# Two-layer hybrid decoder with attention, S5 and convolution mixing, cross-attention, FFNs

A Trainium2 kernel in Tile, and a series of changes to it. Each change is traced through the code, then its result is given.

For each of two layers the kernel runs `ffn`, `mixer`, `cross` and a second `ffn` over 256 tokens, held as two tiles `x[0]` and `x[1]` of 128 tokens by 1,024 features. `Weights` streams weight halves into six `raw` slots by the sync queue, and splits each one into a high and a low tile of `p4`, so that `mm3` forms a product from three matmuls accumulated in a PSUM bank. Activations are transposed by the tensor engine in `emit_T` and read back through `xs`, whose column index names a token chunk and a feature chunk. Side work runs from `tick`: generators in `gens`, one step of each per tick, and task lists in `lanes` and the `fill` lists, these paced by the time estimates of `Pace`. Instructions are emitted in code order under `tc.manual_schedule()`, while the framework derives the semaphore waits for data from the tiles that each instruction reads and writes, and gives slots of `p4`, `p2`, `raw` and `psum` at the first write.

## The inputs

The reference program's inputs, by name, type and shape:

~~~text
x: float32 [1, 256, 1024]
mem: float32 [1, 256, 1024]
ffn1_w_in: float32 [2, 1024, 5632]
ffn1_w_out: float32 [2, 2816, 1024]
ffn1_ln_g: float32 [2, 1024]
ffn1_ln_b: float32 [2, 1024]
mix_w_in: float32 [2, 1024, 7936]
swa_sinks: float32 [2, 8]
swa_proj: float32 [2, 512, 1024]
s5_a_re: float32 [2, 32, 64]
s5_a_im: float32 [2, 32, 64]
s5_log_step: float32 [2, 32]
s5_b_re: float32 [2, 32, 64, 16]
s5_b_im: float32 [2, 32, 64, 16]
s5_c_re: float32 [2, 32, 16, 64]
s5_c_im: float32 [2, 32, 16, 64]
s5_d: float32 [2, 512]
s5_glu_w: float32 [2, 512, 512]
s5_glu_b: float32 [2, 512]
s5_proj: float32 [2, 512, 1024]
conv_w: float32 [2, 31, 512]
conv_b: float32 [2, 512]
conv_ln_g: float32 [2, 512]
conv_ln_b: float32 [2, 512]
conv_proj: float32 [2, 512, 1024]
diff_lq1: float32 [2, 64]
diff_lk1: float32 [2, 64]
diff_lq2: float32 [2, 64]
diff_lk2: float32 [2, 64]
diff_norm_g: float32 [2, 128]
diff_proj: float32 [2, 512, 1024]
mix_w_out: float32 [2, 1024, 1024]
mix_ln_g: float32 [2, 1024]
mix_ln_b: float32 [2, 1024]
mem_ln_g: float32 [1024]
mem_ln_b: float32 [1024]
cross_wq: float32 [2, 1024, 512]
cross_wkv: float32 [2, 1024, 1024]
cross_wo: float32 [2, 512, 1024]
cross_ln_g: float32 [2, 1024]
cross_ln_b: float32 [2, 1024]
ffn2_w_in: float32 [2, 1024, 5632]
ffn2_w_out: float32 [2, 2816, 1024]
ffn2_ln_g: float32 [2, 1024]
ffn2_ln_b: float32 [2, 1024]
~~~

## The kernel

This version passes the check below. Parts that the changes do not touch are left out, as marked.

~~~python
import math
from contextlib import ExitStack
import concourse.bass as bass
import concourse.tile as tile
from concourse import mybir
from concourse._compat import with_exitstack
F32 = mybir.dt.float32
F32R = mybir.dt.float32r
I32 = mybir.dt.int32
BF16 = mybir.dt.bfloat16
AF = mybir.ActivationFunctionType
ALU = mybir.AluOpType
AX = mybir.AxisListType
P = 128
D = 1024
SEQ = 256
DEPTH = 2
FFN = 2816
ALPHA = (2.0 * DEPTH) ** 0.25
EPS = 1e-5
NEG = -1e30
GELU_C = math.sqrt(2.0 / math.pi)
C_AQ, C_AK, C_DQ, C_DK, C_DV, C_SU, C_CU, C_GL = 0, 512, 768, 1280, 1792, 2304, 2816, 3840
NRAW = 6
CAP_FFN = 10
CAP_MIX = 6
CAP_MIX_END = 9
N4 = 36
N2 = 11
POOL_CONV = (3,)
SLIP = 0.0
FILL = 5.0
class Half:
    def __init__(self, hi, lo, n):
        self.h = hi.rearrange("p (k n) -> p k n", n=n)
        self.l = lo.rearrange("p (k n) -> p k n", n=n)
class Weights:
    def __init__(self, nc, V, S, raw_pool, new_tile, units):
        self.V, self.S = V, S
        self.nc, self.raw_pool, self.new_tile, self.units = nc, raw_pool, new_tile, units
        self.n_dma = self.n_split = self.n_taken = self.n_freed = 0
        self.raw, self.ready = {}, {}
        self.cap = CAP_FFN
        self.hold = False
    def _dma(self):
        u, h = divmod(self.n_dma, 2)
        key, ap, k, n = self.units[u]
        t = self.raw_pool.tile([P, 1024], F32, tag="raw", name="raw")
        k //= 2
        if key == "aq":
            d = t.rearrange("p (k r g d) -> p k r g d", k=k, r=4, g=2)
            for kc in range(k):
                for g in range(2):
                    self.nc.sync.dma_start(out=d[:, kc, :, g], in_=ap[:, h * k + kc, g * 256:(g + 1) * 256].rearrange("p (r d) -> p r d", d=64))
        else:
            self.nc.sync.dma_start(out=t.rearrange("p (k n) -> p k n", n=n), in_=ap[:, h * k:(h + 1) * k])
        self.raw[self.n_dma] = t
        self.n_dma += 1
    def _split(self):
        i = self.n_split
        while self.n_dma <= i:
            self._dma()
        src = self.raw.pop(i)
        hi, lo = self.new_tile(F32R), self.new_tile(F32R)
        self.S.copy(out=hi, in_=src)
        self.V.tensor_tensor(out=lo, in0=src, in1=hi.bitcast(F32), op=ALU.subtract)
        self.ready[i] = Half(hi, lo, self.units[i // 2][3])
        self.n_split += 1
    def pump(self, n=1):
        while n > 0 and not self.hold and self.n_split < 2 * len(self.units) and self.n_split - self.n_freed < self.cap:
            self._split()
            n -= 1
        while self.n_dma < 2 * len(self.units) and self.n_dma - NRAW + 1 <= self.n_split:
            self._dma()
    def take(self, key):
        i = self.n_taken
        if i >= self.n_split:
            self._split()
        self.pump()
        assert self.units[i // 2][0] == key, (self.units[i // 2][0], key)
        self.n_taken += 1
        return self.ready.pop(i)
    def free(self, n=1):
        self.n_freed += n
        self.pump()
class Pace:
    COST = {"pe": (0.0, 0.00042), "dve": (0.07, 0.00104), "act": (0.03, 0.00093), "pool": (0.1, 0.0022)}
    AHEAD = 6.0
    def __init__(self):
        self.t = dict.fromkeys(self.COST, 0.0)
        self.ready = {}
        self.last = 0.0
    def wrap(self, eng, name):
        return Paced(self, eng, name)
# ... lines 95 to 111 left out
    def parts(self, x):
        size = 1 + sum((n - 1) * abs(st) for st, n in list(x.ap)[1:])
        o = x.offset % max(1, list(x.ap)[0][0])
        return [(x.tensor.name, i) for i in range(o // 128, (o + size - 1) // 128 + 1)]
class Paced:
    def __init__(self, pace, eng, name):
        self.pace, self.eng, self.name = pace, eng, name
    def __getattr__(self, op):
        f = getattr(self.eng, op)
        def emit(*a, **k):
            aps = [x for x in list(a) + [v for n, v in k.items() if n not in ("out", "accum_out")] if hasattr(x, "tensor")]
            out = k["out"] if "out" in k else aps.pop(0)
            if "dma" not in op:
                self.pace.issue(self.name, op, out, aps, "accum_out" in k)
            return f(*a, **k)
        return emit
@with_exitstack
def hybrid_decoder_kernel(ctx: ExitStack, tc: tile.TileContext, io, dbg=None, depth=DEPTH):
    nc = tc.nc
    V, S, G, T = nc.vector, nc.scalar, nc.gpsimd, nc.tensor
    out = io["out"]
    if dbg and "_pe" in dbg:
        T = dbg["_pe"](T)
    pace = Pace()
    est = pace.t
    T, V, S, G = (pace.wrap(e, n) for e, n in ((T, "pe"), (V, "dve"), (S, "act"), (G, "pool")))
    def mark(name):
        if dbg and "_mark" in dbg:
            dbg["_mark"](name)
    const = ctx.enter_context(tc.tile_pool(name="const", bufs=1))
    raw_pool = ctx.enter_context(tc.tile_pool(name="raw", bufs=NRAW))
    p4 = ctx.enter_context(tc.tile_pool(name="p4", bufs=N4))
    p2 = ctx.enter_context(tc.tile_pool(name="p2", bufs=N2))
    small = ctx.enter_context(tc.tile_pool(name="small", bufs=16))
    psum = ctx.enter_context(tc.tile_pool(name="psum", bufs=8, space=bass.MemoryType.PSUM))
    dram = ctx.enter_context(tc.tile_pool(name="dram", bufs=1, space=bass.MemoryType.DRAM))
    ctx.enter_context(tc.manual_schedule())
    def ps():
        return psum.tile([P, 512], F32, tag="b", name="b")
    def t4(dt=F32):
        return p4.tile([P, 1024], dt, tag="s4", name="s4")
    def t2(dt=F32):
        return p2.tile([P, 512], dt, tag="s2", name="s2")
    def sm(n=16):
        return small.tile([P, 32], F32, tag="sm", name="sm")[:, 0:n]
    def dump(name, ap):
        if dbg is not None and name in dbg:
            nc.sync.dma_start(out=dbg[name], in_=ap)
    def mm3(o, lh, ll, rh, rl, start, stop, skip=False):
        T.matmul(o, lh, rh, start=start, stop=False, skip_group_check=skip)
        T.matmul(o, lh, rl, start=False, stop=False, skip_group_check=skip)
        T.matmul(o, ll, rh, start=False, stop=stop, skip_group_check=skip)
    def mm(o, lhsT, rhs, start=True, stop=True, skip=False):
        T.matmul(o, lhsT, rhs, start=start, stop=stop, skip_group_check=skip)
    def tt(eng, o, a, b, op):
        eng.tensor_tensor(out=o, in0=a, in1=b, op=op)
    def stt(o, a, s, b, op0, op1):
        V.scalar_tensor_tensor(out=o, in0=a, scalar=s, in1=b, op0=op0, op1=op1)
    def ts(eng, o, a, s1, s2, op0, op1):
        eng.tensor_scalar(out=o, in0=a, scalar1=s1, scalar2=s2, op0=op0, op1=op1)
    def w_cols(key, ap, c0):
        rows = ap.shape[0]
        return [(key, ap[r:r + 512, c0:c0 + 512].rearrange("(k p) n -> p k n", p=P), 4, 512) for r in range(0, rows, 512)]
    def w_256(key, ap, c0):
        return [(key, ap[:, c0:c0 + 256].rearrange("(k p) n -> p k n", p=P), 8, 256)]
    def w_rows(key, ap, r0):
        return [(key, ap[r0:r0 + 256, :].rearrange("(k p) n -> p k n", p=P), 2, 1024)]
# ... lines 179 to 189 left out
    MIX_ORDER = (3, 0, 1, "swa_proj", "glu", "diff_proj", "s5_proj", 2, "conv_proj")
    units = []
    for l in range(depth):
# ... lines 193 to 198 left out
        for it in MIX_ORDER:
            if isinstance(it, int):
                for h in range(1 if it == 3 else 0, 2):
                    units += w_cols("gl", wi, C_GL + it * D + h * 512)
            elif it == "glu":
                units += w_cols("glu", io["s5_glu_w"][l], 0)
            else:
                for h in range(2):
                    units += w_cols(it, io[it][l], h * 512)
        for h in range(2):
            units += w_cols("mix_out", io["mix_w_out"][l], h * 512)
        units += w_cols("kv", io["cross_wkv"][l], 0) + w_cols("wq", io["cross_wq"][l], 0) + w_cols("kv", io["cross_wkv"][l], 512)
        for h in range(2):
            units += w_cols("wo", io["cross_wo"][l], h * 512)
        units += ffn_units(io["ffn2_w_in"][l], io["ffn2_w_out"][l])
    W = Weights(nc, V, S, raw_pool, t4, units)
    x_in = io["x"].rearrange("b (c p) d -> b c p d", p=P)
    m_in = io["mem"].rearrange("b (c p) d -> b c p d", p=P)
    x = [t4(), t4()]
    nc.sync.dma_start(out=x[0], in_=x_in[0, 0])
    for _ in range(3):
        W._dma()
    nc.sync.dma_start(out=x[1], in_=x_in[0, 1])
    W.pump(0)
    iota = t4()
    ident = const.tile([P, P], F32, name="ident")
    G.iota(iota[:, 0:P], pattern=[[1, P]], base=0, channel_multiplier=-1, allow_small_or_imprecise_dtypes=True)
    G.tensor_scalar(out=ident, in0=iota[:, 0:P], scalar1=0.0, scalar2=1.0, op0=ALU.is_equal, op1=ALU.mult)
    mhalf = const.tile([P, 8], F32, name="mhalf")
    G.memset(mhalf, -0.5)
    def bcast_rows(dst, row):
        nc.sync.dma_start(out=dst, in_=row.partition_broadcast(P))
    def transpose_blocks(src, nb):
        b = ps()
        for i in range(nb):
            T.transpose(b[:, i * P:(i + 1) * P], src[:, i * P:(i + 1) * P], ident)
        return b
    def split_psum(b, hi, lo, scale=None):
        if scale is None:
            S.copy(out=hi, in_=b)
            tt(V, lo, b, hi.bitcast(F32), ALU.subtract)
        else:
            S.activation(out=hi, in_=b, func=AF.Copy if isinstance(scale, float) else AF.Identity, scale=scale)
            stt(lo, b, scale, hi.bitcast(F32), ALU.mult, ALU.subtract)
    def new_T():
        return [[t4(F32R), t4(F32R)], [t4(F32R), t4(F32R)]]
    def emit_T(xc, xT, c, halves=(0, 1)):
        for h in halves:
            b = transpose_blocks(xc[:, h * 512:(h + 1) * 512], 4)
            split_psum(b, *(xT[s][h][:, c * 512:(c + 1) * 512] for s in range(2)))
    def xs(xT, s, kc, c=None):
        t, k = xT[s][kc // 4], kc % 4
        if len(xT) == 3:
            t = t[:, k * SEQ:(k + 1) * SEQ]
            return t if c is None else t[:, c * P:(c + 1) * P]
        if c is None:
            return t.rearrange("p (c k t) -> p k c t", c=2, k=4)[:, k]
        return t[:, c * 512 + k * P:c * 512 + (k + 1) * P]
    def rstd(r, var, eps):
        n = r.shape[1]
        V.tensor_scalar(out=r, in0=var, scalar1=eps, scalar2=None, op0=ALU.add)
        tt(G, r, r, mhalf[:, 0:n], ALU.pow)
    class Norm:
        def __init__(self, z, g, b, eps):
            self.z, self.g, self.b, self.eps = z, g, b, eps
            self.st, self.mv, self.r = sm(12), sm(2), sm(1)
        def half(self, h, bank=None, f=None):
            s = slice(h * 512, (h + 1) * 512)
            if bank is not None:
                stt(self.z[:, s], bank, f, self.z[:, s], ALU.mult, ALU.add)
            V.bn_stats(out=self.st[:, h * 6:(h + 1) * 6], in_=self.z[:, s])
        def scale(self):
            V.bn_aggr(out=self.mv, in_=self.st)
            V.tensor_scalar(out=self.r, in0=self.mv[:, 1:2], scalar1=self.eps, scalar2=None, op0=ALU.add)
            tt(G, self.r, self.r, mhalf[:, 0:1], ALU.pow)
        def apply(self, h):
            s = slice(h * 512, (h + 1) * 512)
            stt(self.z[:, s], self.z[:, s], self.mv[:, 0:1], self.g[:, s], ALU.subtract, ALU.mult)
            stt(self.z[:, s], self.z[:, s], self.r, self.b[:, s], ALU.mult, ALU.add)
        def finish(self, pump):
            self.scale()
            if pump:
                W.pump()
            self.apply(0)
            self.apply(1)
    def block_norm(xc, g, b):
        return Norm(xc, g, b, EPS / (ALPHA * ALPHA))
    def load_ln(g_row, b_row):
        g, b = t4(), t4()
        bcast_rows(g, g_row)
        bcast_rows(b, b_row)
        return g, b
    lanes, ready = {}, {}
    gens, fill, pfill = [], [], []
    clock = [0]
    def lane(name, tasks):
        lanes[name] = list(tasks)
    def run_task(name, q):
        _, key, f = q.pop(0)
        pace.last = 0.0
        wait = f() or 0.0
        ready[name, key] = pace.last + 0.2 + wait
    def tick():
        clock[0] += 1
        W.pump()
        for g in list(gens):
            if next(g, None) is None:
                gens.remove(g)
        for name, q in lanes.items():
            if q and q[0][0] <= clock[0] and ready.get((name, q[0][1]), 0.0) <= est["pe"] + SLIP:
                run_task(name, q)
        while fill and est["dve"] < est["pe"] + FILL:
            fill.pop(0)()
        while pfill and est["pool"] < est["pe"] + FILL:
            pfill.pop(0)()
    def ensure(name):
        q = lanes.get(name, [])
        while q:
            run_task(name, q)
    def prod_tok(keys, xT, nk, before_c1=None, done=None):
        hv = {}
        banks = [[None, None] for _ in keys]
        for c in range(2):
            for i, key in enumerate(keys):
                b = ps()
                for kc in range(nk):
                    if before_c1 and c == 0 and i == len(keys) - 1 and kc in (nk - 5, nk - 2):
                        before_c1((0,) if kc == nk - 5 else (1,))
                    if c == 0 and kc % 2 == 0:
                        hv[i, kc // 2] = W.take(key)
                    w = hv[i, kc // 2]
                    if before_c1 and c == 0 and i == 0:
                        mm(b, xs(xT, 0, kc, c), w.h[:, kc % 2], kc == 0, False)
                        mm(b, xs(xT, 0, kc, c), w.l[:, kc % 2], False, False)
                        if kc == nk - 1:
                            for k in range(nk):
                                mm(b, xs(xT, 1, k, c), hv[i, k // 2].h[:, k % 2], False, k == nk - 1)
                    else:
                        mm3(b, xs(xT, 0, kc, c), xs(xT, 1, kc, c), w.h[:, kc % 2], w.l[:, kc % 2], kc == 0, kc == nk - 1)
                    if c == 1 and kc % 2 == 1:
                        W.free()
                    if kc % 4 == 3:
                        tick()
                banks[i][c] = b
                if done:
                    done(i, c, b)
        return banks
# ... lines 346 to 359 left out
    def ffn(xT, x, ln, before_c1, after_start=None, res=None, cap_end=CAP_FFN):
# ... lines 361 to 387 left out
        def step_mid(bk):
            t, hi, lo = t2(), t2(F32R), t2(F32R)
            S.activation(out=t, in_=bk[0], func=AF.Tanh, scale=0.5)
            stt(t, t, 1.0, bk[0], ALU.add, ALU.mult)
            tt(V, t, t, bk[1], ALU.mult)
            S.copy(out=hi, in_=t)
            tt(V, lo, t, hi.bitcast(F32), ALU.subtract)
            return hi.rearrange("p (f t) -> p f t", t=SEQ), lo.rearrange("p (f t) -> p f t", t=SEQ)
        n_f = FFN // P
        done = [[0, 0], [0, 0]]
        acc = None
        def out_mm(w, gT, f, c, h):
            mm3(acc[c][h], gT[0][:, f, c * P:(c + 1) * P], gT[1][:, f, c * P:(c + 1) * P],
                w.h[:, 0, h * 512:(h + 1) * 512], w.l[:, 0, h * 512:(h + 1) * 512], done[c][h] == 0, done[c][h] == n_f - 1)
            done[c][h] += 1
        def step_out(gT, nf):
            for f in range(nf):
                w = W.take("out")
                for c in range(2):
                    for h in range(2):
                        out_mm(w, gT, f, c, h)
                W.free()
                tick()
        g0 = (t4(F32R).rearrange("p (f t) -> p f t", t=SEQ), t4(F32R).rearrange("p (f t) -> p f t", t=SEQ))
        def start_T():
            for c in range(2):
                b = transpose_blocks(th[c], 4)
                split_psum(b.rearrange("p (f t) -> p f t", t=P), g0[0][:, :, c * P:(c + 1) * P], g0[1][:, :, c * P:(c + 1) * P])
        bk = step_in(start_T)
        cur = step_mid(bk)
        acc = [[ps(), ps()], [ps(), ps()]]
        step_out(g0, 4)
        pend = [cur]
        for s in range(3, 11):
            pend.append(step_mid(step_in()))
            if s < 9:
                step_out(pend.pop(0), 2)
            if s == 9:
                w_ln = load_ln(*ln)
        ws = [(W.take("out"), W.take("out")) for _ in pend]
        W.cap = cap_end
        for c in range(2):
            nm = block_norm(x[c], *w_ln)
            if c == 0:
                for h in range(2):
                    for (w2, gT), f in ((x_, f) for x_ in list(zip(ws, pend))[:-1] for f in range(2)):
                        out_mm(w2[f], gT, f, c, h)
                    if h == 0:
                        tick()
            for h in range(2):
                for i, (w2, gT) in enumerate(zip(ws, pend)):
                    if c == 0 and i < len(ws) - 1:
                        continue
                    for f in range(2):
                        if c == 1 and h == 1 and f == 1 and i > 0 and res is not False:
                            emit_T(x[0], res, 0, (i - 1,))
                        out_mm(w2[f], gT, f, c, h)
                nm.half(h, acc[c][h], 0.25 / ALPHA)
                if c == 0 or h == 0:
                    tick()
            if c == 1:
                W.free(6)
            nm.finish(c == 1)
            if c == 0 and res is None:
                res = new_T()
        W.cap = CAP_FFN
        return x, res
    memD = [[dram.tile([P, 1024], F32, name=f"memT{s}{h}") for h in range(2)] for s in range(2)]
    def mem_norm():
        W.cap = CAP_FFN - 2
        g, b = load_ln(io["mem_ln_g"], io["mem_ln_b"])
        mem = [t4(), t4()]
        for c in range(2):
            nc.sync.dma_start(out=mem[c], in_=m_in[0, c])
        for _ in range(3):
            yield 1
        for c in range(2):
            mt = mem[c]
            nm = Norm(mt, g, b, EPS)
            nm.half(0)
            nm.half(1)
            nm.scale()
            yield 1
            for h in range(2):
                nm.apply(h)
                yield 1
            yield 1
            for h in range(2):
                bk = transpose_blocks(mt[:, h * 512:(h + 1) * 512], 4)
                hi, lo = t2(F32R), t2(F32R)
                split_psum(bk, hi, lo)
                for s, t in enumerate((hi, lo)):
                    nc.sync.dma_start(out=memD[s][h][:, c * 512:(c + 1) * 512], in_=t.bitcast(F32))
                yield 1
        W.cap = CAP_FFN
    memT = []
    def mem_load():
        mT = new_T()
        for s in range(2):
            for h in range(2):
                nc.sync.dma_start(out=mT[s][h].bitcast(F32), in_=memD[s][h])
        memT.append(mT)
    def cross(l, xT, x, before_c1):
        mT = memT.pop()
        W.cap = CAP_FFN
        kb = prod_feat("kv", mT, 8, before_c1)
        kT = t4()
        for m in range(2):
            S.copy(out=kT[:, m * 512:(m + 1) * 512], in_=kb[m])
        sc = 1.0 / math.sqrt(128.0)
        e_all, qs, qTs = [], [], []
        def q_copy(_, c, b):
            qs.append(t2())
            if c:
                V.tensor_copy(out=qs[c], in_=b)
            else:
                S.copy(out=qs[c], in_=b)
        prod_tok(("wq",), xT, 8, None, q_copy)
        def q_trans(c):
            b = transpose_blocks(qs[c], 4)
            qT = t2()
            if c:
                V.tensor_copy(out=qT, in_=b)
            else:
                S.copy(out=qT, in_=b)
            qTs.append(qT)
        def scores(c):
            e = t4()
            mx, sums = sm(4), sm(4)
            sb = [ps(), ps()]
            for h in range(4):
                mm(sb[h // 2][:, (h % 2) * 256:(h % 2 + 1) * 256], qTs[c][:, h * P:(h + 1) * P], kT[:, h * 256:(h + 1) * 256])
            for i in range(2):
                V.tensor_reduce(out=mx[:, 2 * i:2 * i + 2], in_=sb[i].rearrange("p (h k) -> p h k", k=256), axis=AX.X, op=ALU.max)
            nm = sm(4)
            ts(V, nm, mx, -sc, None, ALU.mult, ALU.bypass)
            for h in range(4):
                S.activation(out=e[:, h * 256:(h + 1) * 256], in_=sb[h // 2][:, (h % 2) * 256:(h % 2 + 1) * 256], func=AF.Exp,
                             scale=sc, bias=nm[:, h:h + 1], accum_out=sums[:, h:h + 1])
            r = sm(4)
            V.reciprocal(out=r, in_=sums)
            e3 = e.rearrange("p (h k) -> p h k", k=256)
            tt(V, e3, e3, r.unsqueeze(2).to_broadcast([P, 4, 256]), ALU.mult)
            e_all.append(e)
        v = t4()
        hv = [W.take("kv") for _ in range(4)]
        def v_half(b, c, k0, k1):
            for kc in range(k0, k1):
                w = hv[kc // 2]
                mm3(b, xs(mT, 0, kc, c), xs(mT, 1, kc, c), w.h[:, kc % 2], w.l[:, kc % 2], kc == 0, kc == 7)
                if c == 1 and kc % 2 == 1:
                    W.free()
            tick()
        W.hold = True
        q_trans(0)
        vb = [ps(), ps()]
        v_half(vb[0], 0, 0, 4)
        q_trans(1)
        scores(0)
        v_half(vb[0], 0, 4, 8)
        S.copy(out=v[:, 0:512], in_=vb[0])
        scores(1)
        v_half(vb[1], 1, 0, 4)
        v_half(vb[1], 1, 4, 8)
        S.copy(out=v[:, 512:1024], in_=vb[1])
        w_ln = load_ln(io["cross_ln_g"][l], io["cross_ln_b"][l])
        oT = (t4(F32R), t4(F32R))
        pTs = {}
        def trans(c):
            pT = pTs[c] = t4()
            for i in range(2):
                b = transpose_blocks(e_all[c][:, i * 512:(i + 1) * 512], 4)
                if i:
                    S.copy(out=pT[:, i * 512:(i + 1) * 512], in_=b)
                else:
                    V.tensor_copy(out=pT[:, i * 512:(i + 1) * 512], in_=b)
        def pv(c):
            pT = pTs[c]
            ob = ps()
            for h in range(4):
                for mt in range(2):
                    mm(ob[:, h * P:(h + 1) * P], v[:, mt * 512 + h * P:mt * 512 + (h + 1) * P],
                       pT[:, (2 * h + mt) * P:(2 * h + mt + 1) * P], mt == 0, mt == 1)
            split_psum(ob, *(o[:, c * 512:(c + 1) * 512] for o in oT))
        ws = [[W.take("wo"), W.take("wo")], [W.take("wo"), W.take("wo")]]
        def wo(c, before_end=None):
            nm = block_norm(x[c], *w_ln)
            for h in range(2):
                bk = ps()
                for kc in range(4):
                    if before_end and h == 1 and kc in (1, 3):
                        before_end((kc // 2,))
                    w = ws[h][kc // 2]
                    mm3(bk, oT[0][:, c * 512 + kc * P:c * 512 + (kc + 1) * P], oT[1][:, c * 512 + kc * P:c * 512 + (kc + 1) * P],
                        w.h[:, kc % 2], w.l[:, kc % 2], kc == 0, kc == 3)
                nm.half(h, bk, 1.0 / ALPHA)
                if c == 0 or h == 0:
                    tick()
            if c == 1:
                W.free(4)
            nm.finish(c == 1)
        W.hold = False
        trans(0)
        trans(1)
        pv(0)
        pv(1)
        wo(0)
        res = new_T()
        wo(1, lambda hs: emit_T(x[0], res, 0, hs))
        return x, res
    NL = DEPTH
    prm = {}
    def load_params():
        rows = t2()[:, 0:P]
        rows2 = t4()[:, 0:512]
        V.memset(rows, 0.0)
        nc.sync.dma_start(out=rows[0:32], in_=io["s5_a_re"].rearrange("l (j a) p -> (l j) (a p)", a=2))
        nc.sync.dma_start(out=rows[32:64], in_=io["s5_a_im"].rearrange("l (j a) p -> (l j) (a p)", a=2))
        nc.sync.dma_start(out=rows[64:66], in_=io["diff_norm_g"])
        ls = sm(2)
        nc.sync.dma_start(out=ls[96:128], in_=io["s5_log_step"].rearrange("l (j a) -> (l j) a", a=2))
        yield 1
        yield 1
        V.tensor_copy(out=rows[96:128].rearrange("q (a p) -> q a p", a=2), in_=ls[96:128].unsqueeze(2).to_broadcast([32, 2, 64]))
        r = 0
        for name, n in (("conv_w", 62), ("conv_b", 2), ("s5_glu_b", 2), ("s5_d", 2), ("conv_ln_g", 2), ("conv_ln_b", 2)):
            src = io[name]
            if name == "conv_w":
                src = src.rearrange("l k c -> (l k) c")
            nc.sync.dma_start(out=rows2[r:r + n], in_=src)
            prm[name] = r
            r += n
        for _ in range(4):
            yield 1
        b = ps()
        T.transpose(b[:, 0:P], rows, ident)
        pa = const.tile([P, P], F32, name="pa")
# ... lines 625 to 628 left out
        pc = const.tile([P, 4, 72], F32, name="pc")
# ... lines 630 to 632 left out
        ph = const.tile([P, 4, 4], F32, name="ph")
        ts(V, ph, pc[:, :, 68:72], 0.5, None, ALU.mult, ALU.bypass)
        ng = const.tile([P, 2], F32, name="ng")
# ... lines 636 to 639 left out
        sink = const.tile([P, NL, 8], F32, name="sink")
# ... lines 641 to 651 left out
        nlam = const.tile([P, NL], F32, name="nlam")
# ... lines 653 to 657 left out
    def make_biases():
        biasA = const.tile([P, 8, 256], BF16, name="biasA")
        biasD = const.tile([P, 4, 256], BF16, name="biasD")
# ... lines 661 to 671 left out
        mask = const.tile([P, 12], F32, name="mask")
# ... lines 673 to 683 left out
    def s5_scalars():
# ... lines 685 to 687 left out
        keep = const.tile([P, 5, 32], F32, name="s5k")
        n_ = [0]
        def w():
            n_[0] += 1
            return work[:, n_[0] - 1]
# ... lines 693 to 737 left out
        stt(sn, sn, 1.0, y, ALU.add, ALU.mult)
        yield 1
        ts(V, cn, z, 1.0 / f(14), None, ALU.mult, ALU.bypass)
        for cf in (-1.0 / f(12), 1.0 / f(10), -1.0 / f(8), 1.0 / f(6), -1.0 / f(4), 1.0 / f(2)):
            stt(cn, cn, cf, z, ALU.add, ALU.mult)
        yield 1
        ts(V, cn, cn, -1.0, 1.0, ALU.mult, ALU.add)
        ct, st_ = w(), w()
# ... lines 746 to 751 left out
        tt(V, ni, mag, st_, ALU.mult)
        yield 1
        tt(V, den, ar, ar, ALU.mult)
        tt(V, z, ai, ai, ALU.mult)
# ... lines 756 to 760 left out
        tt(V, cr, cr, den, ALU.mult)
        yield 1
        tt(V, ci, ni, ar, ALU.mult)
        tt(V, z, nr, ai, ALU.mult)
        tt(V, ci, ci, z, ALU.subtract)
        tt(V, ci, ci, den, ALU.mult)
        pw = const.tile([P, 8, 2, 32], F32, name="pw")
        V.tensor_copy(out=pw[:, 0, 0], in_=ct)
        V.tensor_copy(out=pw[:, 0, 1], in_=st_)
        for i in range(1, 8):
            a, b = pw[:, i - 1, 0], pw[:, i - 1, 1]
            tt(V, z, b, b, ALU.mult)
            tt(V, y, a, a, ALU.mult)
            tt(V, pw[:, i, 0], y, z, ALU.subtract)
            stt(pw[:, i, 1], a, 2.0, b, ALU.mult, ALU.mult)
            yield 1
        m4 = const.tile([P, 32], F32, name="m4")
        tt(V, m4, mag, mag, ALU.mult)
        tt(V, m4, m4, m4, ALU.mult)
        prm.update(m4=m4, cr=cr, ci=ci, lr=keep[:, 3], li=ni, pw=pw)
    def cmul(o, a, b, conj, tmp, eng=None):
        e = eng or V
        m0, m1 = tmp
        tt(e, m0, a[0], b[0], ALU.mult)
        tt(e, m1, a[1], b[1], ALU.mult)
        tt(e, o[0], m0, m1, ALU.add if conj else ALU.subtract)
        tt(e, m0, a[1], b[0], ALU.mult)
        tt(e, m1, a[0], b[1], ALU.mult)
        tt(e, o[1], m0, m1, ALU.subtract if conj else ALU.add)
    s5_raw = {}
    def s5_load(l):
        bn = t2()
        bv = [bn[:, i * 256:(i + 1) * 256].rearrange("p (j c) -> p j c", j=16) for i in range(2)]
        cn = [t2(), t2()]
        for i, n in enumerate(("s5_b_re", "s5_b_im")):
            nc.sync.dma_start(out=bv[i], in_=io[n][l].rearrange("(j a) p c -> (a p) j c", a=2))
        for t, n in zip(cn, ("s5_c_re", "s5_c_im")):
            src = io[n][l].rearrange("(q g) c p -> (g c) q p", q=4)
            for a in range(2):
                nc.sync.dma_start(out=t.rearrange("p (q a s) -> p q a s", q=4, a=2)[:, :, a], in_=src)
        s5_raw[l] = bv, cn
    def s5_prepare(l, res):
# ... lines 803 to 806 left out
        bv, cn = s5_raw.pop(l)
        tm = [t2()[:, 0:256].rearrange("p (j c) -> p j c", j=16) for _ in range(2)]
        Ck, C4 = [t4(), t4()], t2()
        Ckv = [js(t) for t in Ck]
        for i in range(2):
# ... lines 812 to 819 left out
        B = [t4(), t4()]
# ... lines 821 to 834 left out
        E = [t4(), t4()]
# ... lines 836 to 845 left out
        for h in range(2):
            BR = [t4(), t4()]
# ... lines 848 to 860 left out
    uD = [dram.tile([512, SEQ], F32, name=f"u{l}") for l in range(DEPTH)]
    yD = [dram.tile([512, SEQ], F32, name=f"y{l}") for l in range(DEPTH)]
    gpad = const.tile([P, 4, SEQ + 30], F32, name="gpad")
    G.memset(gpad[:, :, 0:30], 0.0)
    def mixer(l, xT, x, before_c1, s5):
# ... lines 866 to 868 left out
        L = {}
        def s5_u():
            nc.scalar.dma_start(out=uD[l].rearrange("(q p) t -> p q t", p=P), in_=u3)
            return 4.0
        def s5_gather():
            U = L["U"] = t4()
            src = uD[l].rearrange("(j g c) (s b) -> g s c j b", g=2, c=16, s=4)
            for g in range(2):
                for s in range(4):
                    r = g * 64 + s * 16
                    nc.scalar.dma_start(out=U[r:r + 16].rearrange("p (j b) -> p j b", j=16), in_=src[g, s])
            return 7.0
# ... lines 881 to 892 left out
        def s5_mv(h, i):
            bp, mv = MV[h, i], t4()
            for u in range(2):
                b = transpose_blocks(bp[:, u * 512:(u + 1) * 512], 4)
                S.copy(out=mv[:, u * 512:(u + 1) * 512], in_=b)
            MV[h, i] = mv
# ... lines 899 to 916 left out
        def s5_in(h):
            U = L["U"]
# ... lines 919 to 940 left out
        def s5_state(h):
            m = L.pop(("z", h))
            hs = slice(h * 512, (h + 1) * 512)
            C, Sn = L["E"][0][:, hs], L["E"][1][:, hs]
            n0, n1 = t2(), t2()
            zr, zi = m[1], m[3]
            X = [x_[:, hs].rearrange("p (j b) -> p j b", j=8) for x_ in L["X"]]
            for x_ in X:
                G.memset(x_[:, :, 0:1], 0.0)
            cut = lambda t: t.rearrange("p (j b) -> p j b", j=8)[:, :, 0:63]
            tt(V, m[0], zr, C, ALU.mult)
# ... lines 952 to 956 left out
        def s5_out(h):
            U, X = L["U"], L["X"]
            yb = ps()
            for j in range(8):
                o = yb[:, j * 64:(j + 1) * 64]
                c = slice((8 * h + j) * 64, (8 * h + j + 1) * 64)
                mm(o, MT[h][:, j * P:(j + 1) * P], U[:, c], True, False)
                mm(o, Wm[h, 0][:, j * P:(j + 1) * P], X[0][:, c], False, False)
                mm(o, Wm[h, 1][:, j * P:(j + 1) * P], X[1][:, c], False, True)
            if h == 0:
                L["Y"] = t4()
            S.copy(out=L["Y"][:, h * 512:(h + 1) * 512], in_=yb)
        def s5_scatter():
            Y = L.pop("Y")
            dst = yD[l].rearrange("(j g c) (s b) -> g s c j b", g=2, c=16, s=4)
            for g in range(2):
                for s in range(4):
                    r = g * 64 + s * 16
                    nc.scalar.dma_start(out=dst[g, s], in_=Y[r:r + 16].rearrange("p (j b) -> p j b", j=16))
            return 7.0
        def s5_y():
            yT = L["yT"] = t4()
            nc.scalar.dma_start(out=yT.rearrange("p (q t) -> p q t", q=4), in_=yD[l].rearrange("(q p) t -> p q t", p=P))
            return 6.0
        def s5_act(k):
            yT = L["yT"]
            if k == 0:
                L.update(yh=t4(F32R), yl=t4(F32R), p=t4())
            yh, yl, p = L["yh"], L["yl"], L["p"]
            y3 = yT.rearrange("p (q t) -> p q t", q=4)
            for a in range(2):
# ... lines 988 to 993 left out
                elif k == 1:
                    stt(p[:, s], p[:, s], 1.0 / 0.044715, yv, ALU.add, ALU.mult)
                    S.activation(out=p[:, s], in_=p[:, s], func=AF.Tanh, scale=GELU_C * 0.044715)
                else:
                    stt(yv, p[:, s], 1.0, yv, ALU.add, ALU.mult)
                    S.activation(out=yh[:, s], in_=yv, func=AF.Copy, scale=0.5)
            if k == 2:
# ... lines 1001 to 1005 left out
                del L["p"]
        dvb, g3b = prod_tok(("dv", "gl"), xT, 8, before_c1)
        t = t4()
        dv = [t[:, 0:512], t[:, 512:1024]]
# ... lines 1010 to 1151 left out
        def inverse(sums, d=None):
            r = sm(8)
            if d is not None:
                tt(V, sums, sums, d, ALU.add)
            V.reciprocal(out=r, in_=sums)
            return r
        def transposed(e0, e1, n):
            o0, o1 = t2(), t4()
            b = transpose_blocks(e0, n)
            S.copy(out=o0[:, 0:n * P], in_=b[:, 0:n * P])
            for i in range(n // 2):
                b = transpose_blocks(e1[:, i * 512:(i + 1) * 512], 4)
                S.copy(out=o1[:, i * 512:(i + 1) * 512], in_=b)
            return o0, o1
        biasA, biasD = prm["biasA"], prm["biasD"]
        osb, dosb = [], []
        def swa_scores(t, c):
            head = lambda r: (r // 2) * 4 + 2 * t + r % 2
            scores(("a", t), c, lambda r, c: aq3[64 * (r // 2):64 * (r // 2) + 64, 2 * t + r % 2, c * P:(c + 1) * P],
                   lambda r, s: akT[64 * (r // 2):64 * (r // 2) + 64, s], lambda r: biasA[:, head(r)])
        def swa_soft(t):
            snk = prm["sink"][:, l].rearrange("p (g u i) -> p g u i", g=2, u=2)[:, :, t]
            s4 = sm(4)
            V.tensor_copy(out=s4.rearrange("p (g i) -> p g i", g=2), in_=snk)
            softmax(("a", t), s4)
        def swa_trans(t):
            e0, e1, sums, d = att["a", t]
            att["a", t] = (*transposed(e0, e1, 4), inverse(sums, d))
        def halves(o):
            if not o:
                t = t4()
                o.extend([t[:, 0:512], t[:, 512:1024]])
            return o
# ... lines 1185 to 1200 left out
        def swa_end():
            aoT = L["aoT"] = (t4(F32R), t4(F32R))
            for c in range(2):
                b = transpose_blocks(osb[c], 4)
                o3 = [o.rearrange("p (k t) -> p k t", t=SEQ)[:, :, c * P:(c + 1) * P] for o in aoT]
                split_psum(b.rearrange("p (k t) -> p k t", t=P), o3[0], o3[1])
        def attention_lane(name, scores, soft, mix, trans, pv, end):
            o = [(scores, 0, 1), (scores, 0, 0), (soft, 0), (scores, 1, 1), (scores, 1, 0), (mix, 0), (trans, 0), (soft, 1), (pv, 0), (mix, 1), (trans, 1), (pv, 1)]
            o = [x for x in o if x[0]]
            lane(name, [(0, ("s", t) if f is scores else t, lambda f=f, t=t, k=k: f(t, *k)) for f, t, *k in o] + [(0, 1, end)])
# ... lines 1211 to 1219 left out
        def diff_scores(t, c):
            hd = lambda r: 2 * t + r % 2
            scores(("d", t), c, lambda r, c: dq3[64 * (r // 2):64 * (r // 2) + 64, hd(r), c * P:(c + 1) * P],
                   lambda r, s: dk3[64 * (r // 2):64 * (r // 2) + 64, hd(r), s], lambda r: biasD[:, hd(r)])
        def diff_soft(t):
            softmax(("d", t), None)
# ... lines 1226 to 1239 left out
        def diff_trans(t):
            e0, e1, ra = att["d", t]
            att["d", t] = (*transposed(e0, e1, 2), ra)
# ... lines 1243 to 1263 left out
        def diff_end():
            doT = L["doT"] = (t4(F32R), t4(F32R))
            for c in range(2):
                b = transpose_blocks(dosb[c], 4)
                o3 = [o.rearrange("p (k t) -> p k t", t=SEQ)[:, :, c * P:(c + 1) * P] for o in doT]
                split_psum(b.rearrange("p (k t) -> p k t", t=P), o3[0], o3[1], scale=prm["ng"][:, l:l + 1])
        attention_lane("diff", diff_scores, diff_soft, diff_mix, diff_trans, diff_pv, diff_end)
        merged = []
        def gate(br):
# ... lines 1273 to 1275 left out
            for h in range(1 if br == 3 else 0, 2):
                bk = prod_tok(("gl",), xT, 8)[0]
                for c in range(2):
                    S.activation(out=gs[c][:, h * 512:(h + 1) * 512], in_=bk[c], func=AF.Tanh, scale=0.5)
        def project(key, oT, br, first=False):
            gs = gates.pop(br)
            if first:
# ... lines 1283 to 1348 left out
        def merge_last(h, c, b):
            if h == 0 and c == 1:
                emit_T(merged[0], mT, 0)
            s = slice(h * 512, (h + 1) * 512)
            stt(gs[c][:, s], gs[c][:, s], 1.0, b, ALU.add, ALU.mult)
            tt(V, merged[c][:, s], merged[c][:, s], gs[c][:, s], ALU.add)
        prod_tok(("conv_proj", "conv_proj"), [[L["hT"][0]], [L["hT"][1]], 1], 4, None, merge_last)
        dump(f"merged{l}", merged[0])
        mark("mix out")
        W.cap = CAP_FFN
        hv = {}
        for c in range(2):
            nm = block_norm(x[c], *w_ln)
            for h in range(2):
                b = ps()
                for kc in range(8):
                    if c == 0 and kc % 2 == 0:
                        hv[h, kc // 2] = W.take("mix_out")
                    if c == 0 and h == 1 and kc in (2, 4):
                        emit_T(merged[1], mT, 1, (kc // 2 - 1,))
                    if c == 1 and h == 1 and kc in (5, 7):
                        emit_T(x[0], res, 0, (kc // 2 - 2,))
                    w = hv[h, kc // 2]
                    mm3(b, xs(mT, 0, kc, c), xs(mT, 1, kc, c), w.h[:, kc % 2], w.l[:, kc % 2], kc == 0, kc == 7)
                    if kc % 4 == 3 and not (c == 1 and h == 1):
                        tick()
                nm.half(h, b, 0.5 / ALPHA)
                if c == 1:
                    W.free(4)
            nm.finish(c == 1)
            if c == 0:
                mem_load()
                res = new_T()
                W.cap = CAP_MIX_END
        return x, res
    xT = new_T()
    emit_T(x[0], xT, 0)
    def prepare(l):
        s5_load(l)
        if l == 0:
            make_biases()
            yield from load_params()
        else:
            for _ in range(6):
                yield 1
        yield from s5_prepare(l, s5)
    s5 = {}
    for l in range(depth):
        mark(f"ffn1 {l}")
        x, nT = ffn(xT, x, (io["ffn1_ln_g"][l], io["ffn1_ln_b"][l]), lambda hs: emit_T(x[1], xT, 1, hs), prepare(l))
        xT = nT
        dump(f"ffn1_{l}", x[0])
        mark(f"mixer {l}")
        x, nT = mixer(l, xT, x, lambda hs: emit_T(x[1], xT, 1, hs), s5)
        xT = nT
        dump(f"mix_{l}", x[0])
        mark(f"cross {l}")
        x, nT = cross(l, xT, x, lambda hs: emit_T(x[1], xT, 1, hs))
        xT = nT
        dump(f"cross_{l}", x[0])
        last = l == depth - 1
        mark(f"ffn2 {l}")
        x, nT = ffn(xT, x, (io["ffn2_ln_g"][l], io["ffn2_ln_b"][l]), lambda hs: emit_T(x[1], xT, 1, hs), res=False if last else None, cap_end=CAP_FFN + 2)
        xT = nT
        dump(f"ffn2_{l}", x[0])
    o = out.rearrange("b (c p) d -> b c p d", p=P)
    for c in range(2):
        for h in range(2):
            nc.sync.dma_start(out=o[0, c, :, h * 512:(h + 1) * 512], in_=x[c][:, h * 512:(h + 1) * 512])
_INS = ['x', 'mem', 'ffn1_w_in', 'ffn1_w_out', 'ffn1_ln_g', 'ffn1_ln_b', 'mix_w_in', 'swa_sinks', 'swa_proj',
        's5_a_re', 's5_a_im', 's5_log_step', 's5_b_re', 's5_b_im', 's5_c_re', 's5_c_im', 's5_d', 's5_glu_w', 's5_glu_b', 's5_proj',
# ... lines 1420 to 1424 left out
_OUTS = [((1, 256, 1024), 'float32')]
def kernel(**inputs):
# ... lines 1427 to 1433 left out
    for name in _INS:
        a = _np.ascontiguousarray(inputs[name])
        arrays[f"in_{name}_dram"] = a
        io[name] = nc.dram_tensor(f"in_{name}_dram", a.shape, _mybir.dt.from_np(a.dtype), kind="ExternalInput").ap()
    io["out"] = nc.dram_tensor("out_0_dram", _OUTS[0][0], _mybir.dt.float32, kind="ExternalOutput").ap()
# ... lines 1439 to 1443 left out
~~~

## The check

Each version is built for the chip and then run in the instruction-level simulator with its race detector on. The run must end, and the outputs must be finite and agree with the reference within bounds. A version can fail by a data race (a PSUM bank conflict among them), a semaphore race, a deadlock, NaN or inf, wrong values, a read of memory that it has not written, or a refusal by the build. The simulator fills memory that was never written with NaN and refuses most reads of bytes that still belong to an earlier tile. Tile gives a tile its slot at its first write; tiles of one tag take their slots in the order in which the code first writes them, while other ready work may be reordered; a deadlock over slots is found when the kernel is built.

## Change 1, to the kernel above

~~~diff
--- before.py
+++ after.py
@@ -972,7 +972,7 @@
             for g in range(2):
                 for s in range(4):
                     r = g * 64 + s * 16
-                    nc.scalar.dma_start(out=dst[g, s], in_=Y[r:r + 16].rearrange("p (j b) -> p j b", j=16))
+                    nc.gpsimd.dma_start(out=dst[g, s], in_=Y[r:r + 16].rearrange("p (j b) -> p j b", j=16))
             return 7.0
         def s5_y():
             yT = L["yT"] = t4()
~~~

The eight stores in `s5_scatter` that write `Y` to `yD[l]` are now issued from the gpsimd queue in place of the scalar queue. Two things are to be checked: whether the load in `s5_y`, still on the scalar queue, waits until all eight stores to `yD[l]` have landed, and whether the gpsimd queue, taken in order, can reach these stores without a circular wait on `Y`.

`yD[l]` is a tile of the `dram` pool, so its reads and writes are tracked like those of any tile. Each store writes `dst[g, s]`: 16 values of c, 16 of j and 64 of b, or 16,384 elements. Eight of them make 131,072, which is 512 × 256 with each element named once. The load in `s5_y` reads all of `yD[l]`, so it overlaps all eight stores and waits for the completion of each. The Trainium skill, "DMA: Bandwidth & Descriptors", states that a shared queue does not order a DMA after an earlier DMA's write and that the full completion semaphore does, so the scalar queue never supplied this order.

`Y` is written by the two `S.copy` calls of `s5_out`, emitted before `L.pop("Y")`. Each store reads 16 partitions over all 1,024 columns and waits for both. `nc.gpsimd.dma_start`, like `nc.scalar.dma_start`, bypasses `Paced`, so `est` and every decision in `tick` are unchanged. No tile is added, first writes keep their order, and each store's data waits point to instructions emitted earlier. No circle closes on `Y`.

Verdict: it passes the check.

Result: the version passed the check.

## Change 2, to the kernel above

~~~diff
--- before.py
+++ after.py
@@ -215,7 +215,9 @@
     x_in = io["x"].rearrange("b (c p) d -> b c p d", p=P)
     m_in = io["mem"].rearrange("b (c p) d -> b c p d", p=P)
     x = [t4(), t4()]
-    nc.sync.dma_start(out=x[0], in_=x_in[0, 0])
+    nc.sync.dma_start(out=x[0][:, 0:512], in_=x_in[0, 0, :, 0:512])
+    W._dma()
+    nc.sync.dma_start(out=x[0][:, 512:1024], in_=x_in[0, 0, :, 512:1024])
     for _ in range(3):
         W._dma()
     nc.sync.dma_start(out=x[1], in_=x_in[0, 1])
~~~

The load of `x[0]` is split into two column halves, with one `W._dma()` call placed between them ahead of the existing three. Two things are to be checked: whether every read of `x[0]` waits for the half or halves it covers, and whether the `raw` tiles requested before the first `_split` fit in `NRAW` slots in their order of first write.

`x[0]` has 1,024 columns, and the two loads write 0:512 and 512:1024 from the same column ranges of `x_in[0, 0]`. `emit_T` reads it through `transpose_blocks(xc[:, h * 512:(h + 1) * 512], 4)`, so each half's transposes lie inside one load's range and wait for that load's completion. `Norm.half` slices at the same boundary. A wider read overlaps both loads and waits for both. The tile takes its `p4` slot at the first half, still ahead of `x[1]`, because `W._dma()` writes only a `raw` tile.

One `W._dma()` call and then three give `n_dma` = 4. `W.pump(0)` splits nothing, since n is 0. Its second loop tests `self.n_dma - NRAW + 1 <= self.n_split`: -1 and 0 pass, 1 does not, so `n_dma` stops at 6. Six tiles meet `NRAW = 6` slots. A seventh load is emitted by `pump` only once `n_split` is at least 1, when `_split` has already emitted the copy and the subtract that are the last readers of the first `raw` tile. Every first write has a slot.

Verdict: it passes the check.

Result: the version passed the check.

## Change 3, to the kernel above

~~~diff
--- before.py
+++ after.py
@@ -477,7 +477,7 @@
                 hi, lo = t2(F32R), t2(F32R)
                 split_psum(bk, hi, lo)
                 for s, t in enumerate((hi, lo)):
-                    nc.sync.dma_start(out=memD[s][h][:, c * 512:(c + 1) * 512], in_=t.bitcast(F32))
+                    nc.sync.dma_start(out=memD[s][h].rearrange("p (k t) -> p k t", t=SEQ)[:, :, c * P:(c + 1) * P], in_=t.bitcast(F32).rearrange("p (k t) -> p k t", t=P))
                 yield 1
         W.cap = CAP_FFN
     memT = []
@@ -494,15 +494,16 @@
         kT = t4()
         for m in range(2):
             S.copy(out=kT[:, m * 512:(m + 1) * 512], in_=kb[m])
+        qb = prod_tok(("wq",), xT, 8)[0]
         sc = 1.0 / math.sqrt(128.0)
-        e_all, qs, qTs = [], [], []
-        def q_copy(_, c, b):
-            qs.append(t2())
+        e_all, qTs, sbs = [], [], []
+        def q_copy(c):
+            q = t2()
             if c:
-                V.tensor_copy(out=qs[c], in_=b)
+                V.tensor_copy(out=q, in_=qb[c])
             else:
-                S.copy(out=qs[c], in_=b)
-        prod_tok(("wq",), xT, 8, None, q_copy)
+                S.copy(out=q, in_=qb[c])
+            return q
         def q_trans(c):
             b = transpose_blocks(qs[c], 4)
             qT = t2()
@@ -539,6 +540,7 @@
                     W.free()
             tick()
         W.hold = True
+        qs = [q_copy(0), q_copy(1)]
         q_trans(0)
         vb = [ps(), ps()]
         v_half(vb[0], 0, 0, 4)
@@ -568,7 +570,8 @@
                 for mt in range(2):
                     mm(ob[:, h * P:(h + 1) * P], v[:, mt * 512 + h * P:mt * 512 + (h + 1) * P],
                        pT[:, (2 * h + mt) * P:(2 * h + mt + 1) * P], mt == 0, mt == 1)
-            split_psum(ob, *(o[:, c * 512:(c + 1) * 512] for o in oT))
+            o3 = [o.rearrange("p (k t) -> p k t", t=SEQ)[:, :, c * P:(c + 1) * P] for o in oT]
+            split_psum(ob.rearrange("p (k t) -> p k t", t=P), o3[0], o3[1])
         ws = [[W.take("wo"), W.take("wo")], [W.take("wo"), W.take("wo")]]
         def wo(c, before_end=None):
             nm = block_norm(x[c], *w_ln)
~~~

`memD` and `oT` are now written with the k index outside the token index, and the query copies move out of `prod_tok` to a later point. Two things are to be checked: whether `xs` on `mT` and the slices in `wo` read the column order now written, and whether the banks in `qb` stay held until `q_copy` without exhausting the `psum` pool.

In `mem_norm`, feature block k of token chunk c now goes to column k * 256 + c * 128 of `memD[s][h]`, so the eight 128-column blocks stand in the order (k, c) = (0,0), (0,1), (1,0), (1,1) and on. `mem_load` copies this unchanged into `mT = new_T()`, a list of length 2. In `xs` the branch `len(xT) == 3` is therefore not taken, and the read is `t[:, c * 512 + k * P:c * 512 + (k + 1) * P]`, block 4c + k. `v_half` for c = 0 and kc = 1 fetches block 1, which holds feature block 0 of tokens 128 to 255, and multiplies it by the weight rows of feature block 1. The values are already wrong here. `oT` has the same fault afterwards: `pv` writes at k * 256 + c * 128, while `wo` reads at `c * 512 + kc * P`.

`qb` holds two of the eight `psum` banks. After `prod_tok` returns, no `ps()` call stands before `q_copy(0)` and `q_copy(1)`; the next one is in `q_trans(0)`. The banks are released in time. Cross-attention thus ends with finite but scrambled sums, which are added into `x`.

Verdict: it gives wrong values.

Result: the version gave wrong values.

~~~text
output 0 (1, 256, 1024): relative error 1.392e+00 (under 2e-2 is asked for); farthest at (0, 122, 726): -4.523794174194336 for 2.6616368293762207
~~~

## Change 4, on top of change 2

~~~diff
--- before.py
+++ after.py
@@ -461,7 +461,7 @@
         mem = [t4(), t4()]
         for c in range(2):
             nc.sync.dma_start(out=mem[c], in_=m_in[0, c])
-        for _ in range(3):
+        for _ in range(5):
             yield 1
         for c in range(2):
             mt = mem[c]
@@ -577,8 +577,8 @@
             for h in range(2):
                 bk = ps()
                 for kc in range(4):
-                    if before_end and h == 1 and kc in (1, 3):
-                        before_end((kc // 2,))
+                    if before_end and h == 1 and kc == 3:
+                        before_end((0,))
                     w = ws[h][kc // 2]
                     mm3(bk, oT[0][:, c * 512 + kc * P:c * 512 + (kc + 1) * P], oT[1][:, c * 512 + kc * P:c * 512 + (kc + 1) * P],
                         w.h[:, kc % 2], w.l[:, kc % 2], kc == 0, kc == 3)
@@ -591,8 +591,11 @@
         W.hold = False
         trans(0)
         trans(1)
+        W.pump()
         pv(0)
+        W.pump()
         pv(1)
+        W.pump()
         wo(0)
         res = new_T()
         wo(1, lambda hs: emit_T(x[0], res, 0, hs))
@@ -974,7 +977,7 @@
             for g in range(2):
                 for s in range(4):
                     r = g * 64 + s * 16
-                    nc.scalar.dma_start(out=dst[g, s], in_=Y[r:r + 16].rearrange("p (j b) -> p j b", j=16))
+                    nc.gpsimd.dma_start(out=dst[g, s], in_=Y[r:r + 16].rearrange("p (j b) -> p j b", j=16))
             return 7.0
         def s5_y():
             yT = L["yT"] = t4()
@@ -1384,7 +1387,9 @@
                 W.cap = CAP_MIX_END
         return x, res
     xT = new_T()
-    emit_T(x[0], xT, 0)
+    emit_T(x[0], xT, 0, (0,))
+    W._split()
+    emit_T(x[0], xT, 0, (1,))
     def prepare(l):
         s5_load(l)
         if l == 0:
~~~

`mem_norm` waits longer, `before_end` in `wo` runs once, `W.pump()` and `W._split()` calls are added, and the `s5_scatter` stores move to the gpsimd queue. Two things are to be checked: whether the added pumps and split leave `p4` slots for the tiles first written after them, and whether both halves of `x[0]` are transposed into `res` before `ffn` reads it.

`pump` splits only while `self.n_split - self.n_freed < self.cap`, and `cross` sets `W.cap = CAP_FFN`, which is 10 halves or 20 tiles. The three new pumps stay under that bound. Beside those 20, `cross` holds two x, two `w_ln`, two `oT`, `v`, two `e` and two `pT` around `trans` and `pv`: 31 of `N4 = 36`. With all four of `res` counted, and `v`, `e` and `pT` past their last reads by then, that gives at most 30. The early `W._split()` raises `n_split` from 0 to 1 and writes two `p4` tiles, beside two x, `iota` and the four of `xT`. Slots suffice.

`emit_T(x[0], res, 0, hs)` writes one feature half per entry of `hs`. In `wo(1, ...)` the callback now runs once, under `h == 1 and kc == 3`, with `(0,)`. So `res[0][0]` and `res[1][0]` receive columns 0:512, while `res[0][1]` and `res[1][1]` receive nothing there. The callback given to `ffn`, `emit_T(x[1], xT, 1, hs)`, writes only columns 512:1024. For kc 4 to 7 and c = 0, `xs` returns columns 0:512 of `xT[s][1]`. Those bytes still belong to an earlier `s4` tile, and the read by `ffn` is refused; a chip would multiply stale data.

Verdict: it reads memory that it has not written, or goes out of bounds.

Result: the version read memory that it had not written, or went out of bounds.

~~~text
RuntimeError: Attempt to read data for sbuf tensor s4_5958 (id: 854) accessed memory that's potentially conflicting with
  - s4_5602 (line 152, id: 799)
~~~
